# A change to a kernel

A Trainium2 kernel in raw Bass. Each change is traced through the code before it is run; then its result is given, and at the end why.

## The inputs

From the reference program:

~~~python
D_MODEL = 1024
BATCH = 1
SEQ = 512
DEPTH = 1
D_MIX = D_MODEL
C_CONV = D_MIX // 2
C_POOL = D_MIX - C_CONV
CONV_HEADS = 8
CONV_WIDTH = 31
POOL_WINDOWS = (2, 4, 8, 16)
N_POOL_GROUPS = len(POOL_WINDOWS)
POOL_GROUP = C_POOL // N_POOL_GROUPS
D_IN = 2 * C_CONV + C_POOL
D_FF = ((8 * D_MODEL // 3 + 255) // 256) * 256
RMS_EPS = 1e-6
LN_EPS = 1e-5
DEPTH_2 = 2
CHUNK = 64
Q_BLOCK = 128
N_A_LAYERS = DEPTH_2 // 2
N_B_LAYERS = DEPTH_2 - N_A_LAYERS
HEAD_DIM = 64
FOX_HEADS = D_MODEL // HEAD_DIM
DIFF_HEADS = D_MODEL // (2 * HEAD_DIM)
DIFF_V_DIM = 2 * HEAD_DIM
D_FF_2 = 2816
CONV_WIDTH_2 = 3
ROPE_THETA = 10000.0
RMS_EPS_2 = 1e-5
DN_ALPHA = (2 * DEPTH_2) ** 0.25
DN_BETA = (8 * DEPTH_2) ** -0.25
_drawn_inputs = setup_inputs
def setup_inputs(seed=0):
    out = dict(first_inputs(seed))
    for name, value in second_inputs(seed + 1).items():
        if name != "x":
            out[name + "_2"] = value
    return out
def setup_inputs(seed=0):
    import zlib
    import numpy as np
    out = dict(_drawn_inputs(seed))
    spreads = {}
    factors = {'b_in': 5.846, 'ln_b': 5.491, 'b_subln_g_2': 8.0, 'ffn_conv_b_2': 6.331}
    for name, (base, spread) in spreads.items():
        noise = np.random.default_rng([zlib.crc32(name.encode()), seed]).standard_normal(out[name].shape)
        drawn = base * np.exp(spread * noise) if base else spread * noise
        out[name] = __import__('jax').numpy.asarray(drawn.astype(out[name].dtype))
    for name, factor in factors.items():
        out[name] = (out[name] * factor).astype(out[name].dtype)
    return out
~~~

## The kernel

This version passes the check below. Parts that the changes do not touch are left out, as marked.

~~~python
from contextlib import ExitStack, contextmanager
import numpy as np
import concourse.bass as bass
from concourse import mybir
P = 128
S = 512
D = 1024
DT = D // P
QT = S // P
C_CONV = 512
CT = C_CONV // P
TAPS = 31
# ... lines 13 to 16 left out
HEAD = 64
FOX_HEADS = D // HEAD
CHUNK = 64
KEYS = S - P
# ... lines 21 to 24 left out
UNITS = DT
# ... lines 26 to 35 left out
OPEN = 1
RAW = 2
# ... lines 38 to 41 left out
STAGES = {}
_item, _turn = 0, DT
for _name, _n, _t in (("in", 12, 12), ("out", 8, 8), ("gu0", 2 * FT, 2 * FT), ("down0", 8 * len(DOWN), 8),
                      ("qkv1", 4 * UNITS, 4 * UNITS), ("out1", 8, 8), ("gu1", 2 * FT, 2 * FT),
                      ("down1", 8 * len(DOWN), 8), ("qkv2", 4 * UNITS, 4 * UNITS), ("out2", 8, 8),
                      ("gu2", 2 * FT, 2 * FT), ("down2", 8 * len(DOWN), 8)):
    STAGES[_name] = (_item, _turn)
    _item, _turn = _item + _n, _turn + _t
IN_ORDER = [("gate", 0), ("value", 0), ("pool", 0), ("pool", 1), ("gate", 1), ("value", 1),
            ("gate", 3), ("value", 3), ("gate", 2), ("value", 2), ("pool", 2), ("pool", 3)]
PE_TILE = 3
# ... lines 53 to 59 stand in the diff
CENTRED = [NORMS.index(x) for x in ("conv", "out1", "down1", "out2", "down2")]
ENDS = ["out", "down0", "out1", "down1", "out2", "down2"]
TAIL = {x: (6, 7) if x[0] == "o" else (7,) for x in ENDS}
TAIL_BASE = {x: sum(len(TAIL[y]) for y in ENDS[:i]) for i, x in enumerate(ENDS)}
SUM_BASE = {x: DT + sum(DT - len(TAIL[y]) for y in ENDS[:i]) for i, x in enumerate(ENDS)}
# ... lines 65 to 81 left out
class Nth:
    def __init__(self, base, it=0, per=0):
        if isinstance(it, int):
            base, it, per = base + it * per, 0, 0
        self.base, self.it, self.per = base, it, per
    def __add__(self, k):
        return Nth(self.base + k, self.it, self.per)
    def times(self, m, k=0):
        return Nth(self.base * m + k, self.it, self.per * m)
    def n(self, k=0):
        return self.base + k if isinstance(self.it, int) else self.it * self.per + (self.base + k)
    def slot(self, size):
        assert self.per % size == 0
        return self.base % size
    def round(self, size, k=0):
        if isinstance(self.it, int):
            return self.base // size + k
        assert self.per % size == 0
        return self.it * (self.per // size) + (self.base // size + k)
class Chain:
    def __init__(self, eng, sem):
        self.eng, self.sem, self.count, self.it, self.per = eng, sem, 0, None, 0
# ... lines 104 to 111 left out
    def link(self, ins):
        self.did(ins)
        self.sync()
    @contextmanager
    def loop(self, times, per, first=0):
# ... lines 117 to 121 left out
        self.count, self.it = start + per * (times - first), None
def two_blocks(nc, A, out):
    ctx = ExitStack()
    with ctx:
# ... lines 126 to 129 left out
        def sem(name):
            return ctx.enter_context(nc.semaphore(name))
        def sems(name, n):
            return [sem(f"{name}{i}") for i in range(n)]
        xres = sb("xres", [P, DT, S])
        XH = sb("XH", [P, DT, S], F32R)
        XL = sb("XL", [P, DT, S], F32R)
        raw = sb("raw", [P, RAW, DT, P])
# ... lines 138 to 144 left out
        work = sb("work", [P, 6, S])
# ... lines 146 to 153 left out
        first = ExitStack()
# ... lines 155 to 182 left out
        PTH = sb("PTH", [P, 2, QT * KEYS + S - P], F32R, stack=att)
        PTL = sb("PTL", [P, 2, QT * KEYS + S - P], F32R, stack=att)
# ... lines 185 to 188 left out
        wf, wf_h, wf_l = (x.rearrange("p (k h) -> p k h", h=FOX_HEADS)
                          for x in (pmap[:, 0, 0:DT * FOX_HEADS], PTH[:, 0, 0:DT * FOX_HEADS], PTL[:, 0, 0:DT * FOX_HEADS]))
        QX = sb("QX", [P, 2, 2, S], F32R, stack=fox)
        QB = sb("QB", [P, 2, 2, S], F32R, stack=fox)
        KX = sb("KX", [P, 2, S], F32R, stack=fox)
        KB = sb("KB", [P, 2, S], F32R, stack=fox)
        fox.close()
# ... lines 196 to 207 stand in the diff
        CC = work[:, 5, :].bitcast(F32R)
        gate_z, gate_e, gate_one = (pmap[0:FOX_HEADS, i, :] for i in (1, 2, 3))
        part_h = [work[:, 1 + j, :].bitcast(F32R) for j in range(2)]
        part_l = [work[:, 3 + j, :].bitcast(F32R) for j in range(2)]
# ... lines 212 to 215 left out
        bank = [pb("bank0"), pb("bank1")]
        sc = [pb("score0"), pb("score1")]
        tb = [pb("turned0"), pb("turned1")]
        ob = [pb("attended0"), pb("attended1")]
# ... lines 220 to 225 stand in the diff
        par_in = sem("par_in")
        small_in = sem("small_in")
# ... lines 228 to 234 stand in the diff
        bank_read = sems("bank_read", 2)
        consts = sem("consts")
        turned_x = sem("turned_x")
        turned_par = sem("turned_par")
# ... lines 239 to 269 left out
        h_lo = sems("h_lo", 2)
        g_act = sem("g_act")
        ff_lin = sems("ff_lin", 2)
        gate_done = sem("gate_done")
        gate_a, gate_b = sem("gate_a"), sem("gate_b")
        bias_ones = sem("bias_ones")
        q_packed, k_packed = sem("q_packed"), sem("k_packed")
# ... lines 277 to 282 stand in the diff
        qk_hi = sem("qk_hi")
        qk_lo = sem("qk_lo")
        s_done = sems("s_done", 2)
        mx = sems("mx", 2)
        ex = sems("ex", 2)
        pn = sems("pn", 2)
        t_done = sems("t_done", 2)
        pt_h, pt_l = sems("pt_h", 2), sems("pt_l", 2)
        o_done = sems("o_done", 2)
        o_hi = sem("o_hi")
        o_read = sems("o_read", 2)
# ... lines 294 to 297 left out
        y_copied = sems("y_copied", 2)
# ... lines 299 to 315 left out
        kv_w, b_q, b_out = cols(A["kv_w_2"]), cols(A["b_w_q_2"][0]), cols(A["b_w_out_2"][0])
        ff_in = [cols(A["ffn_w_in_2"][i]) for i in range(2)]
        downs = [cols(A["w_down"][0])] + [cols(A["ffn_w_out_2"][i]) for i in range(2)]
        def down_part(i):
            t, j = divmod(i, 4)
            sizes = LAST_DOWN if t == DT - 1 else DOWN
            return sum(sizes[:j]), sizes[j]
        def halves(kt):
# ... lines 324 to 329 stand in the diff
            return (y_copied[1], (n - 3) // 2) if n in (5, 7) else (y_copied[0], min(n, 5 if n == 6 else n) + 1)
        def at(u):
            return bass.ds(u.n(), 1)
        def weave_units(Fori, part):
            part(Nth(0), None)
            part(Nth(1), Nth(0))
            with Fori(0, (UNITS - 2) // 2) as it:
                for j in range(2):
                    part(Nth(2 + j, it, 2), Nth(1 + j, it, 2))
            part(None, Nth(UNITS - 1))
        block = ctx.enter_context(nc.Block())
        @block.sync
        def _(sp):
            def load(g, src, kt=DT):
                if not (isinstance(g.it, int) and g.base < RAW):
                    sp.wait_ge(w_lo, g.times(2).n(2 * (1 - RAW)))
                sp.dma_start(raw[:, g.slot(RAW), 0:kt, 0:src.shape[2]], src).then_inc(w_landed[g.slot(RAW)], 16)
            def stage(name, times, per, source):
                with sp.Fori(0, times) as it:
                    for j in range(per):
                        load(Nth(STAGES[name][0] + j, it, per), *source(it, j))
            xv = A["x"][0].rearrange("(q p) d -> p q d", p=P)
            for i in range(X_LOADS):
                c = slice(i * D // X_LOADS, (i + 1) * D // X_LOADS)
                sp.dma_start(xin[:, :, c], xv[:, :, c]).then_inc(x_in[i], 16)
# ... lines 355 to 358 left out
            def rows(i, r, src, signal):
                n = src.shape[0]
                sp.dma_start(prow[r:r + n, i, :], src).then_inc(signal, 16)
            load_in(0)
            load_in(1)
            for name, (r, n) in ROWS0.items():
                src = A[name]
                if len(src.shape) == 1:
                    src = src.rearrange("(t p) -> t p", p=P)
                else:
                    src = src.rearrange("l (t p) -> (l t) p", p=P)
# ... lines 370 to 379 left out
            sp.dma_start(wpool[:, :, :], A["w_pool"][0].rearrange("i g h -> g i h")).then_inc(small_in, 16)
            for n in range(4, 12):
                load_in(n)
            def tiles(w, first=0):
                def source(it, j):
                    return (w[:, :, bass.ds(it * 4 * P + (first + j) * P, P)],)
                return source
# ... lines 387 to 390 left out
            def down(name, w):
                def source(it, j):
                    k0, kt = down_part(j)
                    return (w[:, k0:k0 + kt, bass.ds(it * 2 * P + j // 4 * P, P)], kt)
                stage(name, DT // 2 - 1, 8, source)
                for i in range(4 * (DT - 2), 4 * DT):
                    k0, kt = down_part(i)
                    load(Nth(STAGES[name][0] + i), w[:, k0:k0 + kt, i // 4 * P:(i // 4 + 1) * P], kt)
# ... lines 399 to 420 stand in the diff
                    sp.wait_ge(bias_ones, 1)
                sp.wait_ge(bank_read[0], turn // 2 + 1)
                for e in range(2):
                    r = slice(HEAD * e, HEAD * e + HEAD)
                    sp.dma_start(QX[0:HEAD, u % 2, e, :].bitcast(F32), part_h[0][r, :].bitcast(F32)).then_inc(q_packed, 16)
                    sp.dma_start(QX[HEAD:P, u % 2, e, :].bitcast(F32), part_l[0][r, :].bitcast(F32)).then_inc(q_packed, 16)
                    sp.dma_start(QB[0:HEAD, u % 2, e, :].bitcast(F32), part_h[0][r, :].bitcast(F32)).then_inc(q_packed, 16)
            def pack_k(u):
                turn = STAGES["qkv1"][1] + 4 * u + 1
                if u:
                    for c in range(2):
                        sp.wait_ge(s_done[c], 4 * u)
                sp.wait_ge(bank_read[1], turn // 2 + 1)
                for e in range(2):
                    r = slice(HEAD * e, HEAD * e + HEAD)
                    sp.dma_start(KX[0:HEAD, e, :].bitcast(F32), part_l[1][r, :].bitcast(F32)).then_inc(k_packed, 16)
                    sp.dma_start(KX[HEAD:P, e, :].bitcast(F32), part_h[1][r, :].bitcast(F32)).then_inc(k_packed, 16)
                    sp.dma_start(KB[0:HEAD, e, :].bitcast(F32), part_h[1][r, :].bitcast(F32)).then_inc(k_packed, 16)
                if u:
                    pack_bias(u)
            def pack_bias(u):
                if u == 0:
                    sp.wait_ge(cc_ready, 2)
                for e in range(2):
                    for lo in range(2):
                        h = 32 * lo + 2 * u + e
                        sp.dma_start(KB[HEAD + lo:HEAD + lo + 1, e, :].bitcast(F32), CC[h:h + 1, :].bitcast(F32)).then_inc(k_packed, 16)
            def fox_load(u, j):
                g = Nth(STAGES["qkv1"][0] + 4 * u + j)
                c = j if j < 2 else 2
                src = a_in[:, :, c * D + u * P:c * D + (u + 1) * P]
# ... lines 452 to 455 left out
            for n in range(4 * UNITS + 8):
# ... lines 457 to 459 left out
                if 0 <= u < UNITS and j == 1:
# ... lines 461 to 463 left out
                if n < 4 * UNITS:
                    fox_load(*divmod(n, 4))
                else:
                    c = n - 4 * UNITS
# ... lines 468 to 475 stand in the diff
            for n in range(2 * QT):
                q, half = divmod(n, 2)
                sp.wait_ge(*y_ready(n))
                sp.dma_start(ov[:, q, half * S:(half + 1) * S], yout[:, n, :]).then_inc(y_out, 16)
            sp.wait_ge(y_out, 16 * 2 * QT)
        @block.gpsimd
        def _(pool):
            own = Chain(pool, gv)
            def low(g, kt=DT):
                s = g.slot(SLOTS)
                for half in range(2):
                    ks = halves(kt)[half]
                    pool.wait_ge(w_hi, g.times(2).n(half + 1))
                    pool.tensor_tensor(WL[:, s, ks, :], raw[:, g.slot(RAW), ks, :], WH[:, s, ks, :].bitcast(F32),
                                       ALU.subtract).then_inc(w_lo, 1)
# ... lines 491 to 493 left out
            pool.affine_select(out=identr[:, :], in_=ident[:, :], compare_op=ALU.not_equal, fill=1.0,
                               base=0, pattern=[[-1, P]], channel_multiplier=1).then_inc(consts, 1)
# ... lines 496 to 505 left out
            pool.affine_select(out=masks[:, 0, :], in_=masks[:, 0, :].bitcast(F32), compare_op=ALU.is_ge, fill=MASKED,
                               base=0, pattern=[[-1, P]], channel_multiplier=1).then_inc(consts, 1)
            pool.memset(masks[0:CHUNK, 1, CHUNK:P].bitcast(F32), MASKED).then_inc(consts, 1)
            for n, q in enumerate(slots):
                pool.memset(small[:, 64 + n:65 + n], 0.0).then_inc(q, OPEN)
            def lows_of_halves(m, follower):
                for h in range(2):
                    c = slice(h * HALF, (h + 1) * HALF)
                    for t in range(DT):
                        i = DT * h + t
                        pool.wait_ge(x_top, half_tile(m, h, t) + 1)
                        src = pairs_of[i // 2 % 3][:, i % 2, :] if m == 1 else xres[:, t, c]
# ... lines 518 to 525 left out
            def pooled(i):
# ... lines 527 to 529 left out
                src, d, side = ppad[:, i, :], 1, 0
                while d < w:
                    dst = psums[:, side, :]
                    own.link(pool.tensor_tensor(dst[:, PAD:], src[:, PAD:], src[:, PAD - d:PAD + S - d], ALU.add))
                    src, d, side = dst, 2 * d, 1 - side
# ... lines 535 to 575 left out
            def lows_of_hidden(name, layer):
                with pool.Fori(0, FT // 2) as it:
                    for j in range(2):
# ... lines 579 to 583 left out
                        pool.tensor_tensor(HL[:, bass.ds(it * 2 + j, 1), :], hid[:, j:j + 1, :],
                                           HH[:, bass.ds(it * 2 + j, 1), :].bitcast(F32), ALU.subtract).then_inc(h_lo[j], 1)
# ... lines 586 to 597 left out
            with pool.Fori(1, UNITS) as it:
                for j in range(4):
                    low(Nth(STAGES["qkv1"][0] + j + 2, it, 4), (UNIT[2:] + UNIT[:2])[j])
            lows("out1")
            lows_of_halves(3, "gu1")
            lows_of_hidden("gu1", 1)
            lows_of_down("down1")
            lows_of_halves(4, "qkv2")
            def sub_low(u):
# ... lines 607 to 612 stand in the diff
                        low(iu.times(4, STAGES["qkv2"][0] + j + 3), (UNIT[3:] + UNIT[:3])[j])
                    elif au is not None and iu is not None:
                        low(iu.times(4, STAGES["qkv2"][0] + j + 2), (UNIT[2:] + UNIT[:2])[j])
# ... lines 616 to 621 stand in the diff
            weave_units(pool.Fori, unit_lows)
            sub_low(Nth(UNITS - 1))
            lows("out2")
            lows_of_halves(5, "gu2")
            lows_of_hidden("gu2", 2)
            lows_of_down("down2", True)
        @block.tensor
        def _(pe):
# ... lines 630 to 633 left out
            def step(g, b, hi, lo, k0, k, kt, start, stop):
                if k == 0:
                    pe.wait_ge(w_lo, g.times(2).n(1))
                if k == kt - kt // 2:
                    pe.wait_ge(w_lo, g.times(2).n(2))
                s = g.slot(SLOTS)
                mm = product(banks[b][:, :], WH[:, s, k, :], WL[:, s, k, :], hi[:, k0 + k, :], lo[:, k0 + k, :],
                             start and k == 0, stop and k == kt - 1)
                if k == kt - 1:
                    mm.then_inc(item_done, 1)
# ... lines 644 to 646 left out
            def bank_free(u):
                pe.wait_ge(bank_read[u.slot(2)], u.round(2))
            def two_items(name, ready, order=tuple(range(DT))):
                g, u = STAGES[name]
                for k in order:
                    ready(k)
                    for j in range(2):
                        if k == order[0]:
                            bank_free(Nth(u + j))
                            pe.wait_ge(w_lo, 2 * (g + j + 1))
# ... lines 657 to 666 left out
            def stage(name, hi=XH, lo=XL):
                m = 1 + ENDS.index(name)
                for j in range(2, DT - 2):
                    whole(name, j, per=DT, x=(hi, lo))
                for b in range(2):
                    bank_free(Nth(STAGES[name][1] + DT - 2 + b))
                    half_item(name, DT - 2 + b, b, hi, lo, 0, DT, 0).then_inc(half_done, 1)
                half_item(name, DT - 2, 0, hi, lo, 0, DT, 1).then_inc(item_done, 1)
                half_stats(m, 0)
                half_item(name, DT - 1, 1, hi, lo, 0, DT, 1, 0, 6)
                half_widen(m, 0)
                half_item(name, DT - 1, 1, hi, lo, 0, DT, 1, 6).then_inc(item_done, 1)
# ... lines 679 to 846 left out
            def unit_steps(name, u):
                turn0 = STAGES[name][1]
                item0 = STAGES[name][0]
                for tile in range(3):
                    for k in range(DT):
                        part, kk = (tile, k) if tile < 2 else (2 + k // 4, k % 4)
                        if k == 0:
                            bank_free(u.times(4, turn0 + tile))
                        step(u.times(4, item0 + part), tile % 2, XH, XL, k - kk, kk, UNIT[part],
                             part < 3, part != 2)
                        yield
            def unit_steps_fed(name, m):
                stage_in_halves(name, m)
                if name == "qkv1":
# ... lines 861 to 880 stand in the diff
                q, k = slice(i * P, (i + 1) * P), slice(0, (i + 1) * P)
                pe.wait_ge(ex[c], used.n() + OPEN)
                pe.matmul(sc[c][:, k], QX[:, slot, e, q], KX[:, e, k], start=True, stop=False)
                pe.matmul(sc[c][:, k], QB[0:HEAD + 2, slot, e, q], KB[0:HEAD + 2, e, k], start=False, stop=False)
                pe.matmul(sc[c][:, q], identr[:, :], masks[:, 0, :], start=False, stop=True).then_inc(s_done[c], 1)
            def turn_map(b, used, src, i):
                pe.wait_ge(pn[b], used.n(1))
                pe.wait_ge(pt_l[b], used.n() + OPEN)
# ... lines 889 to 891 left out
            def attend(e, slot, turn):
                pe.wait_ge(o_read[e], turn.n() + OPEN)
# ... lines 894 to 897 left out
            def weave(steps, slot_work, counts, lead=0):
                for _ in range(lead):
                    next(steps, None)
                for sl, count in enumerate(counts):
                    slot_work(sl)
                    for _ in range(count):
                        next(steps, None)
                for _ in steps:
                    pass
            def out_steps(name, ready, ks):
                g, u = STAGES[name]
                for k in ks:
                    ready(k)
                    for j in range(2):
                        if k == 0:
# ... lines 913 to 920 stand in the diff
                    if sl == 1 and not first_unit(u):
                        turn_v("qkv1", u)
                    if sl < 8:
                        if sl == 0:
                            pe.wait_ge(q_packed, u.times(16 * 6).n(16 * 6))
                            pe.wait_ge(k_packed, u.times(16 * 10).n(16 * 10))
                        score_packed(sl, u.times(4, sl // 2), slot, sl // 2)
# ... lines 928 to 930 left out
                    if sl >= 10:
                        e = sl - 10
                        pe.wait_ge(pt_l[e], u.times(4, 4).n() + OPEN)
                        pe.wait_ge(bank_read[1], u.times(4, STAGES["qkv1"][1] + 3).round(2, 1))
                        attend(e, slot, u)
                return work_of
            def fox_part(iu, au):
                if au is None:
                    unit_steps_fed("qkv1", 2)
                elif iu is None:
                    def ready(k):
                        for e in range(2):
                            pe.wait_ge(o_read[e], k + 1 + OPEN)
# ... lines 944 to 949 left out
                    weave(unit_steps("qkv1", iu), fox_slot(au), FIRST_FOX_STEPS, DT)
                else:
                    weave(unit_steps("qkv1", iu), fox_slot(au), FOX_STEPS)
            pe.wait_ge(consts, CONSTS)
            weave_units(pe.Fori, fox_part)
            stage("out1", OH, OL)
            gate_and_up("gu1", 3)
            down("down1", 1)
            def diff_slot(u):
                slot = u.slot(2)
                first = 4 * UNITS
                def work_of(sl):
                    if sl == 1 and first_unit(u):
                        pe.wait_ge(lam_a, 1)
# ... lines 964 to 980 stand in the diff
                            pe.wait_ge(pt_l[b], u.times(2, first + 2).n() + OPEN)
                        pe.wait_ge(bank_read[1], u.times(4, STAGES["qkv2"][1] + 3).round(2, 1))
                        attend(0, slot, u + UNITS)
                return work_of
            def mean_square(u):
                pe.wait_ge(sub_sq, u.n(1))
                pe.matmul(ob[1][:, :], ones[:, :], osq[:, :], start=True, stop=True).then_inc(sub_var, 1)
            def diff_part(iu, au):
                if au is None:
                    unit_steps_fed("qkv2", 4)
                elif iu is None:
                    def ready(k):
                        pe.wait_ge(sub_lo, k + 1 + OPEN)
                    weave(out_steps("out2", ready, range(DT - 1)), diff_slot(au), (0,) * 5 + (2,) * 7)
# ... lines 995 to 1000 stand in the diff
            stage("out2", OH, OL)
            gate_and_up("gu2", 5)
            down("down2", 2)
            half_stats(6, 1)
            half_widen(6, 1)
            for n in range(2 * QT):
                q, half = divmod(n, 2)
# ... lines 1008 to 1014 left out
        def _(act):
            own = Chain(act, av)
            def high(g, kt=DT):
                s = g.slot(SLOTS)
                act.wait_ge(w_landed[g.slot(RAW)], g.round(RAW, 1) * 16)
                if not (isinstance(g.it, int) and g.base < SLOTS):
                    act.wait_ge(item_done, g.n(1 - SLOTS))
                for ks in halves(kt):
                    act.activation(WH[:, s, ks, :], raw[:, g.slot(RAW), ks, :], ACT.Copy).then_inc(w_hi, 1)
# ... lines 1024 to 1029 left out
            def norm_in_halves(m, follower=None, gain=None, tail_done=lambda: None, copies=lambda h: None):
# ... lines 1031 to 1041 left out
                def shifts(h, p):
# ... lines 1043 to 1047 left out
                    for t in (2 * p, 2 * p + 1):
                        at_t = t + (DT if m > 4 else 0)
                        act.activation(pairs_of[i % 3][:, t % 2, :], wide_mean[h][:, 0:HALF], ACT.Identity,
                                       bias=pcol(f"ln_{gain}_b_2", at_t), scale=pcol(f"ln_{gain}_g_2", at_t)).then_inc(shifted, 1)
                def pair(h, p):
# ... lines 1053 to 1057 left out
                    for t in (2 * p, 2 * p + 1):
                        i = DT * h + t
                        act.wait_ge(xn_ready, DT + half_tile(m, h, t) + 1)
                        src = pairs_of[i // 2 % 3][:, i % 2, :] if m == 1 else xres[:, t, c]
                        act.activation(XH[:, t, c], src, ACT.Copy).then_inc(x_top, 1)
# ... lines 1063 to 1078 left out
            def highs(name):
                with act.Fori(0, 2) as it:
                    for j in range(4):
                        high(Nth(STAGES[name][0] + j + 2, it, 4))
            def highs_of_down(name, last=False):
                with act.Fori(0, DT // 2 - 1) as it:
# ... lines 1085 to 1090 stand in the diff
                if t >= 2:
                    act.wait_ge(sum_tiles, t - 1)
                act.activation(tmp[t % 2], xres[:, t, :], ACT.Square).then_inc(squared, 1)
                if t in (2, 5):
                    high(Nth(t // 4))
            warm(ACT.Sqrt)
            root(0)
            for t in range(DT):
                act.wait_ge(xn_ready, t + 1)
                act.activation(XH[:, t, :], ring[t % 4], ACT.Copy).then_inc(x_hi, 1)
            act.wait_ge(par_ok, 1)
            gates = 0
            for n, (kind, c) in enumerate(IN_ORDER):
                high(Nth(n + 2))
                u = Nth(STAGES["in"][1] + n)
                if kind == "gate":
                    act.wait_ge(item_done, n + 1)
                    if gates >= 2:
                        used = [i for i, x in enumerate(IN_ORDER) if x[0] == "value"][gates - 2]
                        act.wait_ge(bank_read[1], (DT + used) // 2 + 1)
                    act.activation(sig[:, gates % 2, :], bank[0][:, :], ACT.Sigmoid, bias=pcol("b_in", CT + c)).then_inc(bank_read[0], 1)
                    gates += 1
                elif kind == "pool":
                    act.wait_ge(item_done, n + 1)
                    act.wait_ge(consts, CONSTS)
                    act.activation(ppad[:, c, PAD:], bank[u.slot(2)][:, :], ACT.Identity,
                                   bias=pcol("b_in", 2 * CT + c)).then_inc(bank_read[u.slot(2)], 1)
                if 3 <= n < 7:
                    act.wait_ge(taps_split, 2)
                    for j in range((n - 3) * DIAG_CHUNK, min((n - 2) * DIAG_CHUNK, TAPS)):
                        act.activation(dg_h[:, j, :], ident[:, :], ACT.Copy,
                                       scale=tap_h[:, j:j + 1].bitcast(F32)).then_inc(diag_h, 1)
                if n == 10:
                    act.wait_ge(bank_read[1], (DT + in_item("value", PE_TILE)) // 2 + 1)
# ... lines 1125 to 1147 left out
            def gate_hidden(it, j):
# ... lines 1149 to 1151 left out
                act.activation(act_g[:, j, :], ff_banks(it, j)[0][:, :], ACT.Silu).then_inc(bank_read[0], 1)
# ... lines 1153 to 1162 left out
            def load_gates():
                act.wait_ge(item_done, STAGES["qkv1"][0])
                act.dma_start(wf[:, :, :], a_in[:, :, 3 * D:3 * D + FOX_HEADS]).then_inc(wf_in, 16)
# ... lines 1166 to 1176 left out
            def exps(n, used):
                c, k = n % 2, (n // 2 + 1) * P
                act.wait_ge(mx[c], used.n(1))
                act.activation(pmap[:, n % 4, 0:k], sc[c][:, 0:k], ACT.Exp, bias=small[:, n % 4:n % 4 + 1],
                               accum_out=small[:, 4 + n % 4:5 + n % 4]).then_inc(ex[c], 1)
            def map_hi(b, used, head, i):
                act.wait_ge(t_done[b], used.n(1))
                act.activation(keys_of(PTH, head, i),
                               tb[b][:, 0:(i + 1) * P].rearrange("p (j q) -> p j q", q=P), ACT.Copy).then_inc(pt_h[b], 1)
            def value_hi(layer, u):
                act.wait_ge(v_turned, u.n(layer * UNITS + 1))
# ... lines 1188 to 1199 stand in the diff
                for sl in range(13):
                    if au is not None:
                        if sl == 2:
                            value_hi(0, au)
                        if sl < 8:
                            exps(sl, au.times(4, sl // 2))
                        if 2 <= sl < 10:
                            n = sl - 2
                            map_hi(n % 2, au.times(4, n // 2), n % 2, n // 2)
                        if sl >= 11:
# ... lines 1210 to 1212 left out
                            act.activation(OH[r, at(au), :], ob[e][r, :].rearrange("p (a s) -> p a s", a=1), ACT.Copy).then_inc(o_hi, 1)
                    if iu is not None and sl in SLOT_OF_ITEM:
                        j = SLOT_OF_ITEM.index(sl)
                        if j < 2:
                            act.wait_ge(item_done, iu.times(4, STAGES["qkv1"][0] + j + 1).n())
                            if au is not None:
                                act.wait_ge((q_packed, k_packed)[j], iu.times(16 * (6, 10)[j]).n())
                            act.activation(part_h[j], bank[j][:, :], ACT.Copy,
                                           scale=1.0 if j else HEAD ** -0.5).then_inc(qk_hi, 1)
# ... lines 1222 to 1233 left out
            def conv_hidden(name, layer):
                warm(ACT.Silu)
                def hidden(it, j):
                    g = Nth(STAGES[name][0] + 2 * j, it, 4)
                    for side, dst in ((0, act_g), (1, hid)):
                        act.wait_ge(item_done, g.n(1 + side))
                        if side == 0:
                            act.wait_ge(hid_ready[j], Nth(FT * (layer - 1) + j, it, 2).round(2) + OPEN)
                        else:
                            act.wait_ge(h_lo[j], Nth(FT * layer + j, it, 2).round(2) + OPEN)
                        n = it * 2 + (j + FT * side)
                        act.activation(dst[:, j, :], ff_banks(it, j)[side][:, :], ACT.Identity, bias=ff_par(layer - 1, 3, n),
                                       scale=ff_par(layer - 1, 2, n)).then_inc(ff_lin[side], 1)
                        high(g + side + 3)
                    act.wait_ge(bank_read[0], Nth(STAGES[name][1] + 2 * j, it, 4).round(2, 1))
                    act.activation(act_g[:, j, :], act_g[:, j, :], ACT.Silu).then_inc(g_act, 1)
                    act.wait_ge(hid_ready[j], Nth(FT * (layer - 1) + j, it, 2).round(2, 1) + OPEN)
                    act.activation(HH[:, bass.ds(it * 2 + j, 1), :], hid[:, j:j + 1, :], ACT.Copy).then_inc(h_hi, 1)
# ... lines 1252 to 1259 left out
            def load_rope():
                act.wait_ge(item_done, STAGES["qkv2"][0])
                act.dma_start(rope[:, :, :], A["rope"].rearrange("a p s -> p a s")).then_inc(rope_in, 16)
                act.dma_start(lamr[:, :], A["b_lambda_2"].rearrange("o a d -> o (a d)")).then_inc(rope_in, 16)
            norm_in_halves(4, "qkv2", "ffn", load_rope)
            def sub_root(u):
                act.wait_ge(sub_var, u.n(1))
                act.activation(osq[:, :], ob[1][:, :], ACT.Ln, bias=small[:, 46:47], scale=1.0 / P).then_inc(sub_ln, 1)
                act.wait_ge(sub_ln, u.n(1))
                act.activation(osq[:, :], osq[:, :], ACT.Exp, scale=-0.5).then_inc(sub_rs, 1)
# ... lines 1270 to 1272 left out
            def diff_part(iu, au):
                first = 4 * UNITS
                before = None if au is None or (isinstance(au.it, int) and au.base == 0) else au + -1
                for sl in range(13):
# ... lines 1277 to 1291 stand in the diff
                            act.activation(osb[:, :], ob[0][:, :], ACT.Copy).then_inc(o_read[0], 1)
                            if iu is not None:
                                value_out("qkv2", iu)
                            act.wait_ge(o_read[0], au.n(UNITS + 1) + OPEN)
                            act.activation(osq[:, :], osb[:, :], ACT.Square).then_inc(sub_sq, 1)
                    if iu is not None:
                        if sl in (7, 11):
                            j = (sl - 7) // 4
                            act.wait_ge(roped, iu.times(2, j + 1).n())
                            act.activation(QKH[:, iu.slot(2), j, :], qk[:, :], ACT.Copy).then_inc(qk_hi, 1)
                        if sl == 12 and au is None:
                            value_out("qkv2", iu)
                        if sl in (4, 8):
                            j = sl // 4 - 1
                            act.wait_ge(item_done, iu.times(4, STAGES["qkv2"][0] + j + 1).n())
                            for r in range(4):
                                o = r + 1 - 2 * (r % 2)
                                act.activation(rot[32 * r:32 * r + 32, :], bank[j][32 * o:32 * o + 32, :], ACT.Copy).then_inc(rot_ready, 1)
# ... lines 1310 to 1334 left out
        def _(dve):
# ... lines 1336 to 1361 left out
            def moments(n, width, eps, h=None):
# ... lines 1363 to 1365 left out
                count = stat(n, h or 0)
# ... lines 1367 to 1437 left out
            def counted(per):
                return lambda first, times: own.loop(times, per)
# ... lines 1440 to 1465 left out
            def taps(c, a, b):
                for j in range(a, b):
# ... lines 1468 to 1472 left out
                    else:
                        ins = dve.scalar_tensor_tensor(out=part, in0=upad[:, c, j:j + S], scalar=tap(j, c),
# ... lines 1475 to 1481 left out
            def add_conv(c, k):
                if k:
                    dve.wait_ge(cv_sum, k)
                add = dve.tensor_tensor(ssum, ssum, vconv[:, c, :], ALU.add)
# ... lines 1486 to 1603 left out
            def conv_hidden(name, layer):
                def hidden(it, j):
                    h = Nth(FT * (layer - 1) + j, it, 2)
                    for side, dst in ((0, act_g), (1, hid)):
                        n = it * 2 + (j + FT * side)
                        src = ff_banks(it, j)[side]
# ... lines 1610 to 1627 left out
            def make_lambda():
# ... lines 1629 to 1638 left out
                dve.tensor_scalar(lam_row[2], lam_row[2], LAMBDA_INIT, None, ALU.add).then_inc(lam_a, 1)
# ... lines 1640 to 1642 left out
            def head_scaled(u):
                dve.wait_ge(sub_rs, u.n(1))
                dve.scalar_tensor_tensor(out=osb[:, :], in0=osb[:, :], scalar=small[:, 47:48], in1=osq[:, :],
                                         op0=ALU.mult, op1=ALU.mult).then_inc(sub_n, 1)
            def diff_part(iu, au):
                first = 4 * UNITS
                for sl in range(13):
                    if au is not None:
# ... lines 1651 to 1656 left out
                        if sl in (2, 4, 6, 8):
                            i = sl // 2 - 1
                            k, m = (i + 1) * P, 2 * (i % 2)
                            for c in range(2):
                                dve.wait_ge(ex[c], au.times(4, first + i).n(1) + OPEN)
# ... lines 1662 to 1665 left out
                            dve.scalar_tensor_tensor(out=pmap[:, m, 0:k], in0=pmap[:, m, 0:k], scalar=small[:, 8 + m:9 + m],
                                                     in1=pmap[:, m + 1, 0:k], op0=ALU.mult, op1=ALU.subtract).then_inc(pn[i % 2], 1)
                        if sl in (4, 6, 8, 10):
                            i = sl // 2 - 2
                            map_lo(i % 2, au.times(2, first + i // 2), 0, i)
                    if iu is not None and sl in (5, 9):
                        j = (sl - 5) // 4
                        scale = 1.0 if j else HEAD ** -0.5
                        dve.wait_ge(rot_ready, iu.times(8, 4 * j).n(4))
# ... lines 1675 to 1687 stand in the diff
            clear_sums()
            residual("out2", 1, ALPHA, "attn")
            conv_hidden("gu2", 2)
            residual("down2", len(DOWN), ALPHA, "ffn")
            for n in (5, 7):
# ... lines 1693 to 1717 left out
~~~

## The check

Each version is built for the chip and then run in the instruction-level simulator with its race detector on. The run must end, and the outputs must be finite and agree with the reference within bounds. A version can fail by a data race, a semaphore race, a deadlock, NaN or inf, wrong values, a read of memory that it has not written, or a refusal by the build. The simulator fills memory that was never written with NaN and refuses most reads of bytes that still belong to an earlier tile.

## Change 1, to the kernel above

~~~diff
--- before.py
+++ after.py
@@ -53,7 +53,8 @@
 X_LOADS = 4
 FOX_STEPS = (2,) * 12
 FIRST_FOX_STEPS = (0, 0, 1, 1, 2, 2, 2, 2, 2, 2, 1, 1)
-DIFF_STEPS = (2, 2, 2, 2, 2, 2, 2, 2, 1, 3, 3, 1)
+DIFF_STEPS = (2, 2, 2, 2, 2, 2, 2, 3, 2, 2, 3, 0)
+FIRST_DIFF_STEPS = (0, 0, 1, 2, 2, 2, 2, 2, 1, 1, 3, 0)
 DIAG_CHUNK = 8
 NORMS = ["x", "conv", "out", "down0", "out1", "down1", "out2", "down2"]
 NORM = [0, 2, 3, 4, 5, 6, 7]
@@ -196,12 +197,13 @@
         dif = ExitStack()
         QKH = sb("QKH", [P, 2, 2, S], F32R, stack=dif)
         QKL = sb("QKL", [P, 2, 2, S], F32R, stack=dif)
+        QHZ, QLZ = (x[:, 1, 0:2 * S].rearrange("p (c s) -> p c s", c=2) for x in (PTH, PTL))
         rope = sb("rope", [P, 2, S], stack=dif)
         lamr = sb("lamr", [1, 4 * HEAD], stack=dif)
         dif.close()
         att.close()
         vt = work[:, 0, :]
-        rot = work[:, 1, :]
+        rot_sin = work[:, 1, :]
         qk = work[:, 2, :]
         osb = work[:, 3, :]
         osq = work[:, 4, :]
@@ -220,6 +222,7 @@
         wide_rstd, wide_mean = [sc[0], tb[0]], [sc[1], tb[1]]
         halves_of = [bank, ob]
         banks = bank + ob
+        rot = ob[1]
         y_bank = [ob[0], bank[0], bank[1], ob[1], sc[0], sc[1], ob[0], bank[0]]
         x_in = sems("x_in", X_LOADS)
         rows0_in = sem("rows0_in")
@@ -228,7 +231,7 @@
         wf_in = sem("wf_in")
         rope_in = sem("rope_in")
         w_landed = sems("w_landed", RAW)
-        first_map = sem("first_map")
+        first_map = sems("first_map", RAW)
         w_hi = sem("w_hi")
         w_lo = sem("w_lo")
         item_done = sem("item_done")
@@ -277,6 +280,8 @@
         hid_ready = sems("hid_ready", 2)
         roped = sem("roped")
         rot_ready = sem("rot_ready")
+        rope_parts = sem("rope_parts")
+        zeros_ready, q_padded = sem("zeros_ready"), sem("q_padded")
         cc_ready = sem("cc_ready")
         v_turned = sem("v_turned")
         v_hi = sem("v_hi")
@@ -324,6 +329,8 @@
             return slice(0, kt - kt // 2), slice(kt - kt // 2, kt)
         def ff_banks(it, j):
             return ob if isinstance(it, int) and j == 1 else bank
+        def first_unit(u):
+            return isinstance(u.it, int) and u.base == 0
         def keys_of(x, head, i):
             return x[:, head, i * P:i * P + (i + 1) * KEYS].rearrange("p (j s) -> p j s", s=KEYS)[:, :, 0:P]
         def y_ready(n):
@@ -399,22 +406,6 @@
             stage("out", 2, 4, tiles(w_out0))
             stage("gu0", FT // 2, 4, pairs(w_gate, w_up))
             down("down0", downs[0])
-            def units(name, wq, wk, wv):
-                with sp.Fori(0, UNITS) as it:
-                    for j in range(4):
-                        g = Nth(STAGES[name][0] + j, it, 4)
-                        if j < 2 and name == "qkv2":
-                            src = (wq, wk)[j]
-                            sp.wait_ge(w_lo, g.times(2).n(2 * (1 - RAW)))
-                            sp.dma_start(raw[:, g.slot(RAW), :, 0:HEAD],
-                                         src[:, :, bass.ds(it * HEAD, HEAD)]).then_inc(first_map, 16)
-                            sp.wait_ge(first_map, it * 32 + 16 * (j + 1))
-                            sp.dma_start(raw[:, g.slot(RAW), :, HEAD:P],
-                                         src[:, :, bass.ds(it * HEAD + D // 2, HEAD)]).then_inc(w_landed[g.slot(RAW)], 16)
-                        elif j < 2:
-                            load(g, (wq, wk)[j][:, :, bass.ds(it * P, P)])
-                        else:
-                            load(g, wv[:, 4 * (j - 2):4 * (j - 1), bass.ds(it * P, P)], 4)
             def pack_q(u):
                 turn = STAGES["qkv1"][1] + 4 * u
                 if u == 0:
@@ -468,8 +459,42 @@
                     load(Nth(STAGES["out1"][0] + c), a_out[:, :, c * P:(c + 1) * P])
             stage("gu1", FT // 2, 4, pairs(ff_in[0], ff_in[0], FT))
             down("down1", downs[1])
-            units("qkv2", b_q, kv_w[:, :, 0:D], kv_w[:, :, D:2 * D])
-            stage("out2", 2, 4, tiles(b_out))
+            def halves_in(g, lower, upper):
+                sp.wait_ge(w_lo, g.times(2).n(2 * (1 - RAW)))
+                sp.dma_start(raw[:, g.slot(RAW), :, 0:HEAD], lower).then_inc(first_map[g.slot(RAW)], 16)
+                sp.dma_start(raw[:, g.slot(RAW), :, HEAD:P], upper).then_inc(w_landed[g.slot(RAW)], 16)
+            def diff_load(u, j):
+                g = Nth(STAGES["qkv2"][0] + 4 * u + j)
+                if j < 2:
+                    w = (b_q, kv_w[:, :, 0:D])[j]
+                    halves_in(g, w[:, :, u * HEAD:(u + 1) * HEAD], w[:, :, D // 2 + u * HEAD:D // 2 + (u + 1) * HEAD])
+                else:
+                    load(g, kv_w[:, 4 * (j - 2):4 * (j - 1), D + u * P:D + (u + 1) * P], 4)
+            def pad_q(u):
+                if u == 0:
+                    sp.wait_ge(zeros_ready, 2)
+                else:
+                    for c in range(2):
+                        sp.wait_ge(s_done[c], 4 * (UNITS + u))
+                slot, lo_count = u % 2, 2 * u + 1
+                for z, x, ready, count in ((QHZ, QKH, qk_hi, 2 * UNITS + lo_count), (QLZ, QKL, qk_lo, lo_count + OPEN)):
+                    sp.wait_ge(ready, count)
+                    for c in range(2):
+                        r = slice(HEAD * c, HEAD * c + HEAD)
+                        sp.dma_start(z[r, c, :].bitcast(F32), x[r, slot, 0, :].bitcast(F32)).then_inc(q_padded, 16)
+            for n in range(4 * UNITS + 8):
+                u, j = divmod(n - 5, 4)
+                if 0 <= u < UNITS and j == 0:
+                    pad_q(u)
+                if n < 4 * UNITS:
+                    diff_load(*divmod(n, 4))
+                else:
+                    c = n - 4 * UNITS
+                    g, w = Nth(STAGES["out2"][0] + c), b_out[:, :, c * P:(c + 1) * P]
+                    if c < 2:
+                        halves_in(g, w[:, :, 0:HEAD], w[:, :, HEAD:P])
+                    else:
+                        load(g, w)
             stage("gu2", FT // 2, 4, pairs(ff_in[1], ff_in[1], FT))
             down("down2", downs[2])
             ov = out[0].rearrange("(q p) d -> p q d", p=P)
@@ -607,6 +632,8 @@
                 pool.wait_ge(sub_hi, u.n(1))
                 pool.tensor_tensor(OL[:, at(u), :], osb[:, :].rearrange("p (a s) -> p a s", a=1),
                                    OH[:, at(u), :].bitcast(F32), ALU.subtract).then_inc(sub_lo, 1)
+            for x in (QHZ, QLZ):
+                pool.memset(x.bitcast(F32), 0.0).then_inc(zeros_ready, 1)
             def unit_lows(iu, au):
                 for j in range(4):
                     if au is None and j < 3:
@@ -616,6 +643,8 @@
                     if j == 0 and au is not None and not (isinstance(au.it, int) and au.base == 0):
                         sub_low(au + -1)
                     if j < 2 and iu is not None:
+                        pool.wait_ge(rope_parts, iu.times(2, j).n(1))
+                        pool.tensor_tensor(qk[:, :], qk[:, :], rot_sin[:, :], ALU.add).then_inc(roped, 1)
                         pool.wait_ge(qk_hi, iu.times(2, 2 * UNITS + j).n(1))
                         pool.tensor_tensor(QKL[:, iu.slot(2), j, :], qk[:, :], QKH[:, iu.slot(2), j, :].bitcast(F32),
                                            ALU.subtract).then_inc(qk_lo, 1)
@@ -861,20 +890,20 @@
                     head_gates()
                 turn0, item0 = STAGES[name][1], STAGES[name][0]
                 for k in range(DT):
-                    step(Nth(item0 + 2 + k // 4), 3, XH, XL, k - k % 4, k % 4, 4, k < 4, k >= 4)
+                    step(Nth(item0 + 2 + k // 4), 3 if name == "qkv1" else 2, XH, XL, k - k % 4, k % 4, 4, k < 4, k >= 4)
             def turn_v(name, u):
                 pe.wait_ge(bank_read[0], u.times(4, STAGES[name][1] + 2).round(2, 1))
                 bank_free(u.times(4, STAGES[name][1] + 3))
                 for q in range(QT):
                     mm = pe.transpose(bank[1][:, q * P:(q + 1) * P], vt[:, q * P:(q + 1) * P], ident[:, :])
                 mm.then_inc(v_turned, 1)
-            def score(n, used, slot, rows, i):
+            def score(n, used, slot, i):
                 c = n % 2
                 q, k = slice(i * P, (i + 1) * P), slice(0, (i + 1) * P)
                 pe.wait_ge(ex[c], used.n() + OPEN)
-                pe.matmul(sc[c][:, k], QKH[rows, slot, 0, q], QKL[rows, slot, 1, k], start=True, stop=False)
-                pe.matmul(sc[c][:, k], QKH[rows, slot, 0, q], QKH[rows, slot, 1, k], start=False, stop=False)
-                pe.matmul(sc[c][:, k], QKL[rows, slot, 0, q], QKH[rows, slot, 1, k], start=False, stop=False)
+                pe.matmul(sc[c][:, k], QLZ[:, c, q], QKH[:, slot, 1, k], start=True, stop=False)
+                pe.matmul(sc[c][:, k], QHZ[:, c, q], QKH[:, slot, 1, k], start=False, stop=False)
+                pe.matmul(sc[c][:, k], QHZ[:, c, q], QKL[:, slot, 1, k], start=False, stop=False)
                 pe.matmul(sc[c][:, q], identr[:, :], masks[:, 1, :], start=False, stop=True).then_inc(s_done[c], 1)
             def score_packed(n, used, slot, i):
                 c, e = n % 2, n % 2
@@ -913,8 +942,6 @@
                             bank_free(Nth(u + j))
                         step(Nth(g + j), (u + j) % 2, OH, OL, 0, k, DT, True, True)
                         yield
-            def first_unit(u):
-                return isinstance(u.it, int) and u.base == 0
             def fox_slot(u):
                 slot = u.slot(2)
                 def work_of(sl):
@@ -964,17 +991,17 @@
                         pe.matmul(tb[0][:, 0:1], ones[0:1, :], lam_row[2], start=True, stop=True).then_inc(lam_b, 1)
                     if sl == 3 and first_unit(u):
                         pe.wait_ge(lam_d, 1)
-                    if sl == 1:
+                    if sl == 1 and not first_unit(u):
                         turn_v("qkv2", u)
                     if sl == 2 and not (isinstance(u.it, int) and u.base == 0):
                         mean_square(u + -1)
                     if sl < 8:
                         if sl == 0:
+                            pe.wait_ge(q_padded, u.times(64).n(64))
                             pe.wait_ge(qk_lo, u.times(2, 2).n() + OPEN)
-                        rows = slice(HEAD * (sl % 2), HEAD * (sl % 2) + HEAD)
-                        score(sl, u.times(4, first + sl // 2), slot, rows, sl // 2)
-                    if sl in (3, 5, 7, 9):
-                        i = (sl - 3) // 2
+                        score(sl, u.times(4, first + sl // 2), slot, sl // 2)
+                    if sl in (4, 6, 8, 10):
+                        i = sl // 2 - 2
                         turn_map(i % 2, u.times(2, first + i // 2), pmap[:, 2 * (i % 2), :], i)
                     if sl == 11:
                         for b in range(2):
@@ -995,6 +1022,9 @@
                     mean_square(au)
                     for _ in out_steps("out2", ready, [DT - 1]):
                         pass
+                elif first_unit(au):
+                    turn_v("qkv2", au)
+                    weave(unit_steps("qkv2", iu), diff_slot(au), FIRST_DIFF_STEPS, DT)
                 else:
                     weave(unit_steps("qkv2", iu), diff_slot(au), DIFF_STEPS)
             weave_units(pe.Fori, diff_part)
@@ -1085,6 +1115,8 @@
                     for j in range(8):
                         high(Nth(STAGES[name][0] + j + 3, it, 8), DOWN[(j + 3) % 4])
                 for i in range(4 * (DT - 2) + 3, 4 * DT + (0 if last else 2)):
+                    if name == "down1" and i >= 4 * DT:
+                        act.wait_ge(first_map[i - 4 * DT], 16)
                     high(Nth(STAGES[name][0] + i), down_part(i)[1] if i < 4 * DT else DT)
             for t in range(DT):
                 act.wait_ge(bank_read[t % 2], t // 2 + 1)
@@ -1188,12 +1220,16 @@
                 act.activation(VH[:, u.slot(2), :], bank[1][:, :], ACT.Copy).then_inc(v_hi, 1)
             def value_out(name, iu):
                 act.wait_ge(item_done, iu.times(4, STAGES[name][0] + 4).n())
-                src = ob[1] if isinstance(iu.it, int) and iu.base == 0 else bank[0]
+                src = ob[1 if name == "qkv1" else 0] if first_unit(iu) else bank[0]
                 act.activation(vt[:, :], src[:, :], ACT.Copy).then_inc(bank_read[0], 1)
             def unit_high(name, iu, j):
+                if j >= 2 and name == "qkv2":
+                    act.wait_ge(first_map[j - 2], iu.times(16, 16).n(16))
                 high(iu.times(4, STAGES[name][0] + j + 2), (UNIT[2:] + UNIT[:2])[j])
             def first_high(name, j):
                 if j < 3:
+                    if j and name == "qkv2":
+                        act.wait_ge(first_map[j - 1], 32)
                     high(Nth(STAGES[name][0] + j + 3), (UNIT[3:] + UNIT[:3])[j])
             SLOT_OF_ITEM = (4, 8, 10, 12)
             def fox_part(iu, au):
@@ -1277,15 +1313,15 @@
                     if au is not None:
                         if sl == 2:
                             value_hi(1, au)
+                        if sl in (4, 6, 8, 10):
+                            i = sl // 2 - 2
+                            map_hi(i % 2, au.times(2, first + i // 2), 0, i)
                         if sl < 8:
                             exps(sl, au.times(4, first + sl // 2))
                         if sl == 3 and before is not None:
                             sub_root(before)
                         if sl == 5 and before is not None:
                             sub_high(before)
-                        if sl in (3, 5, 7, 9):
-                            i = (sl - 3) // 2
-                            map_hi(i % 2, au.times(2, first + i // 2), 0, i)
                         if sl == 12:
                             act.wait_ge(o_done[0], au.n(UNITS + 1))
                             act.wait_ge(sub_lo, au.n() + OPEN)
@@ -1675,13 +1711,11 @@
                         dve.wait_ge(qk_lo, iu.times(2, j).n() + OPEN)
                         dve.scalar_tensor_tensor(out=qk[:, :], in0=bank[j][:, :], scalar=scale, in1=rope[:, 0, :],
                                                  op0=ALU.mult, op1=ALU.mult).then_inc(bank_read[j], 1)
-                        own.link(dve.scalar_tensor_tensor(out=rot[:, :], in0=rot[:, :], scalar=scale, in1=rope[:, 1, :],
-                                                          op0=ALU.mult, op1=ALU.mult))
-                        dve.wait_ge(bank_read[j], iu.times(4, STAGES["qkv2"][1] + j).round(2, 1))
-                        dve.tensor_tensor(qk[:, :], qk[:, :], rot[:, :], ALU.add).then_inc(roped, 1)
+                        dve.scalar_tensor_tensor(out=rot_sin[:, :], in0=rot[:, :], scalar=scale, in1=rope[:, 1, :],
+                                                 op0=ALU.mult, op1=ALU.mult).then_inc(rope_parts, 1)
                 if au is None:
                     make_lambda()
-            weave_units(counted(36), diff_part)
+            weave_units(counted(32), diff_part)
             head_scaled(Nth(UNITS - 1))
             dve.wait_ge(sub_n, UNITS)
             dve.wait_ge(sub_lo, UNITS + OPEN)
~~~

### Trace

1. Hunks in order.
 - Step tables: `DIFF_STEPS`, new `FIRST_DIFF_STEPS`.
 - `QHZ`, `QLZ`: views of `PTH[:, 1]`, `PTL[:, 1]`. `rot_sin` takes `work[:, 1]`; `rot` becomes PSUM `ob[1]`.
 - Semaphores: `first_map` per raw slot, `rope_parts`, `zeros_ready`, `q_padded`. `first_unit` moves outward.
 - SP: unrolled `diff_load`, `halves_in`, `pad_q`, out2 loads.
 - Pool: two memsets, and the rope add.
 - PE: first V goes to bank 2 (`ob[0]`), full-height `score`, later `turn_map`, early `turn_v` for unit 0.
 - ACT: `first_map` waits, `value_out` source, `map_hi` before `exps`.
 - DVE: `rot_sin` product, loop count 36 to 32.

2. Views. `PTH` has 4*384+384 = 1920 elements per head; `0:2*S` is 1024, so it fits. Could diff's own maps overwrite it? `map_hi(..., 0, i)` and `map_lo(..., 0, i)` use head 0 only; its largest end is 384+4*384 = 1920, inside head 0. Both views are fully memset, then `pad_q` writes rows 64c..64c+63 of plane c. Hence no unwritten bytes, and the other head's rows stay zero. The memsets follow `lows_of_halves(4, "qkv2")`, which follows down1, long after fox's `attend`.

3. Score values. `QLZ·KH + QHZ·KH + QHZ·KL` are the same three products as before; the extra 64 contraction rows multiply zeros by finite K. Operands start at partition 0 with 128 rows, F32R on both sides. Legal and equal.

4. `pad_q` ordering. It waits `s_done[c] >= 4*(UNITS+u)`: fox gives 4 per unit per c, so u=1 waits 36, meaning unit 0's four scores. `qk_hi` 16+2u+1 and `qk_lo` 2u+1+OPEN are exactly Q of unit u. Four DMAs add 64 to `q_padded`; PE waits 64u+64. The next group starts only after scores that themselves waited for this group, so no count can be met by a different group. QKH/QKL slots are rewritten at u+2, after ACT has passed exps of u, which came after those padded scores.

5. Can `pad_q` stall the weights into a cycle? It runs before item n=4u+5, that is (u+1, 1). In the steady part iu=u, ACT takes that item as `unit_high` j=3; `pad_q(u)` needs the QKH write at sl 7 and all scores of u-1 (sl below 8). The diff slot placement of `unit_high` is in left-out lines; with the printed `SLOT_OF_ITEM` it is sl 12. For u=0, item 5 is `first_high` j=2, and Pool reaches its `low` after the j=0 subtraction. No cycle is shown. Last: u=7 at n=33, before out2 c=1, the same pattern.

6. `first_map`. Stage bases are even, so Q lands in slot 0 and K in slot 1. Unit 0 waits 16 in `highs_of_down("down1")` at i=32, 33. Items 4 and 5 wait 32 on indices 0 and 1. `unit_high` j=2 for iu waits 16iu+32, the (iu+2)th; iu=7 asks 144. Are there nine increments? Eight units plus out2 c<2, which also uses `halves_in`: 144 exactly. Both halves have landed before each high, and the slot is reissued only after `w_lo`.

7. Rope on Pool. DVE writes `qk`, then `rot_sin`, and the latter posts `rope_parts`. Is `qk` complete at that point? The Trainium skill's VectorE page describes the pipe emptying before the next op starts, with stale visibility warned of for a following same-engine read. Here the reader is Pool after the second op's completion semaphore, so the warned case does not arise. Pool waits 2iu+j+1, adds, posts `roped`. ACT waits `roped` before reading `qk`; Pool subtracts after `qk_hi`. DVE's next write waits `qk_lo` 2iu+j+OPEN, which covers Pool's add, ACT's read and Pool's subtraction. Pool operands are all SBUF.

8. Could Pool's earlier `low` block the add that ACT now waits for at sl 7? For iu, j=0 it needs high of item 4iu+2, which under the printed slot map is sl 4; `sub_low(before)` needs `sub_high` at sl 5. Both precede sl 7. At j=1 the high is sl 8 and the wait sl 11. No cycle.

9. `ob[1]` sharing. PE's `mean_square(u-1)` at sl 2, ACT's Ln read at sl 3 (fenced by `sub_ln`), then ACT's rot write at sl 4, DVE read at sl 5. The j=1 write at sl 8 follows the sl 7 wait on `roped`, so DVE has read j=0. The next `mean_square` waits `sub_sq`, posted at sl 12 after the sl 11 `roped` wait, so DVE's second read is done. The PSUM page's bank-collision rule is met by these waits. DVE takes one PSUM and one SBUF tensor: legal.

10. Unit 0 V in `ob[0]`: `value_out("qkv2")` reads `ob[0]`, and `turn_v` waits `bank_read[0]` before any `attend(0)` writes it. It stays clear of rot in `ob[1]`. Whether `stage_in_halves` uses `ob` is left out.

11. Map reordering. `turn_map(0)` reads `pmap[:, 0]` at sl 4; exps(4) overwrites that plane. ACT now runs `map_hi(0)` first, which waits `t_done`. The same holds for sl 6 and plane 2. PE issues score(4) before the turn, needing exps(2) only. DVE pn(0) at sl 2 needs exps 0 and 1. The order advances.

12. Steps. `DIFF_STEPS` sums to 24: Q ends at sl 3, K within sl 7 (17). V's first step at sl 7 needs DVE's sl 5 read, which needs ACT sl 4. First table sums to 16, plus lead 8. K of unit 1 starts at sl 2 and needs turned V released; ACT reads it at sl 2, and the DVE low lies in left-out lines. The fox table also starts K at sl 2 after a lead of 8, though its DVE slot is unprinted too, so this remains the least visible point.

13. DVE count: each part loses two `own.link`, two parts per trip, 36-4 = 32. The removed `bank_read` wait guarded only the moved add.

14. Weighing: every printed hazard closes. The riskiest access is rot in `ob[1]` beside `mean_square`, closed by the sl 11 `act.wait_ge(roped, ...)` before `sub_sq`. The residue is the unprinted DVE slot of step 12. The forecast is a pass.

Verdict before the run: it passes the check (chance of passing: 82 in 100).

### Result

The version passed the check. It also gave the right result on a Trainium2 chip.

## Why change 1 passed

A near version failed with a semaphore race:

~~~text
SemaphoreRace: Activation (I-9072) waits for semaphore $111 first_map >= 16, which can be met by SP (I-645) (incremented it to 16) and also by SP (I-648) (incremented it to 32): on hardware the wait may pass after either.
~~~

From that version to this one:

~~~diff
--- before.py
+++ after.py
@@ -232,5 +232,5 @@
         rope_in = sem("rope_in")
         w_landed = sems("w_landed", RAW)
-        first_map = sem("first_map")
+        first_map = sems("first_map", RAW)
         w_hi = sem("w_hi")
         w_lo = sem("w_lo")
@@ -462,5 +462,5 @@
             def halves_in(g, lower, upper):
                 sp.wait_ge(w_lo, g.times(2).n(2 * (1 - RAW)))
-                sp.dma_start(raw[:, g.slot(RAW), :, 0:HEAD], lower).then_inc(first_map, 16)
+                sp.dma_start(raw[:, g.slot(RAW), :, 0:HEAD], lower).then_inc(first_map[g.slot(RAW)], 16)
                 sp.dma_start(raw[:, g.slot(RAW), :, HEAD:P], upper).then_inc(w_landed[g.slot(RAW)], 16)
             def diff_load(u, j):
@@ -1117,5 +1117,5 @@
                 for i in range(4 * (DT - 2) + 3, 4 * DT + (0 if last else 2)):
                     if name == "down1" and i >= 4 * DT:
-                        act.wait_ge(first_map, 16 * (i - 4 * DT + 1))
+                        act.wait_ge(first_map[i - 4 * DT], 16)
                     high(Nth(STAGES[name][0] + i), down_part(i)[1] if i < 4 * DT else DT)
             for t in range(DT):
@@ -1225,10 +1225,10 @@
             def unit_high(name, iu, j):
                 if j >= 2 and name == "qkv2":
-                    act.wait_ge(first_map, iu.times(32, 32).n(16 * (j - 1)))
+                    act.wait_ge(first_map[j - 2], iu.times(16, 16).n(16))
                 high(iu.times(4, STAGES[name][0] + j + 2), (UNIT[2:] + UNIT[:2])[j])
             def first_high(name, j):
                 if j < 3:
                     if j and name == "qkv2":
-                        act.wait_ge(first_map, 32 + 16 * j)
+                        act.wait_ge(first_map[j - 1], 32)
                     high(Nth(STAGES[name][0] + j + 3), (UNIT[3:] + UNIT[:3])[j])
             SLOT_OF_ITEM = (4, 8, 10, 12)
~~~

The riskiest place is the removal of the SP wait between the two half loads. The old code had `sp.wait_ge(first_map, it * 32 + 16 * (j + 1))` before the upper half. `halves_in` now issues both halves at once, and here ACT confirms the lower one.

The line that keeps this right is `.then_inc(first_map[g.slot(RAW)], 16)`. The item bases are even, so Q goes to index 0 and K to index 1. The same index is incremented again only after `sp.wait_ge(w_lo, ...)`. That needs Pool's subtraction, which needs ACT's `high`, which follows the `first_map` wait. So only one load is outstanding per semaphore.

The near version counted both slots on one semaphore. Its message says the wait for 16 can be met by I-645 or by I-648. These are likely unit 0's lower Q and K halves: K's `w_lo` wait concerns an earlier item and does not order it after Q. The deciding rule is in the message. The Trainium skill's DMA page agrees: the writes of two DMAs are not ordered, and two in flight on one semaphore can pass a wait before the first has landed, so each in-flight slot needs its own. The near version on a chip: not run.

The trace in hindsight. Step 6 decided it: it matched `first_map` index to raw slot, counted nine increments to 144 for `iu=7`, and noted that the slot is reissued only after `w_lo`. Those numbers recount correctly.



Step 5 took ACT's item slots from `SLOT_OF_ITEM`, and step 8 did the same. Step 10 left `stage_in_halves` open, and step 12 left DVE's unprinted slot for turned V open. The simulator pass settles these as far as deadlock and races in the simulator go. The right result on a chip agrees with step 7's use of `rope_parts` to cover `qk`, without proving it for every run.

To carry over. When a wait between two DMA issues is removed, check whether another DMA's increment can now meet a later wait on the same semaphore. One semaphore per in-flight slot, reissued only after the consumer's release, closes it.
